# A change to a kernel

A Trainium2 kernel in raw Bass. Each change is traced through the code before it is run; then its result is given, and at the end why.

## The inputs

From the reference program:

~~~python
D_MODEL = 1024
BATCH = 1
SEQ = 128
DEPTH = 1
DEC_BATCH = 1
DEC_SEQ = 1024
PAST_LEN = 128
GRID_W = 64
MLA_HEADS = 4
MLA_NOPE = 128
MLA_ROPE = 64
MLA_QK = MLA_NOPE + MLA_ROPE
MLA_V = 128
Q_RANK = 512
KV_RANK = 256
ROPE_AXIS = MLA_ROPE // 2
ROPE_BASE = 10000.0
Q_BLOCK = 128
RET_HEADS = 4
RET_DK = 128
RET_DV = 128
RET_CHUNK = 128
IN_SIZES = (Q_RANK, KV_RANK, MLA_ROPE, RET_HEADS * RET_DK, RET_HEADS * RET_DK, RET_HEADS * RET_DV, RET_HEADS * RET_DV)
IN_DIM = Q_RANK + KV_RANK + MLA_ROPE + 2 * RET_HEADS * RET_DK + 2 * RET_HEADS * RET_DV
MIX_DIM = MLA_HEADS * MLA_V + RET_HEADS * RET_DV
PEER_HEADS = 8
PEER_QDIM = 256
PEER_HALF = PEER_QDIM // 2
N_KEYS = 128
N_EXPERTS = N_KEYS * N_KEYS
PEER_TOPK = 16
PEER_BLOCK = 128
EPS = 1e-6
kernel_name = "hybrid_mla_retention_peer_diffusion_step"
~~~

The reference program's inputs, by name, type and shape:

~~~text
x_prompt: float32 [1, 128, 1024]
x_sample: float32 [1, 1024, 1024]
c: float32 [1, 1024]
cache_ckv: float32 [1, 1, 128, 256]
cache_krope: float32 [1, 1, 128, 64]
state_ret: float32 [1, 1, 2, 4, 128, 128]
c_ctx: float32 [1024]
w_ada: float32 [1, 1024, 6144]
b_ada: float32 [1, 6144]
norm1_w: float32 [1, 1024]
w_in: float32 [1, 1024, 2880]
q_norm_w: float32 [1, 512]
w_uq: float32 [1, 512, 768]
kv_norm_w: float32 [1, 256]
w_ukv: float32 [1, 256, 1024]
q_head_norm_w: float32 [1, 192]
k_head_norm_w: float32 [1, 192]
ret_decay_logit: float32 [1, 2, 4]
ret_gn_w: float32 [1, 512]
w_out: float32 [1, 1024, 1024]
norm2_w: float32 [1, 1024]
w_pq: float32 [1, 1024, 2048]
sub_keys1: float32 [1, 128, 128]
sub_keys2: float32 [1, 128, 128]
u_table: float32 [1, 16384, 1024]
v_table: float32 [1, 16384, 1024]
~~~

## The kernel

This version passes the check below. Parts that the changes do not touch are left out, as marked.

~~~python
import numpy as np
import concourse.bass as bass
from concourse import mybir
from contextlib import ExitStack
F32 = mybir.dt.float32
F32R = mybir.dt.float32r
U16 = mybir.dt.uint16
U32 = mybir.dt.uint32
BF16 = mybir.dt.bfloat16
ALU = mybir.AluOpType
ACT = mybir.ActivationFunctionType
AX = mybir.AxisListType
P = 128
D = 1024
KD = D // P
TILES = 9
CTX = TILES
T = TILES * P
HEADS = 4
# ... lines 20 to 31 left out
N_KEYS = 128
N_EXPERTS = N_KEYS * N_KEYS
GROUP = 3
SPARSE = 3
DENSE_AT = SPARSE * P
# ... lines 37 to 42 stand in the diff
    j, i = np.meshgrid(np.arange(P), np.arange(P), indexing="ij")
    k_scale = np.float32(P ** -0.5)
    grid = np.zeros((P, 2, P), np.float32)
# ... lines 46 to 74 left out
        self.eng, self.sem, self.base, self.n = eng, sem, 0, 0
# ... lines 76 to 81 left out
def tiles_in_two_stages(eng, pre, post):
# ... lines 83 to 85 left out
    with eng.Fori(0, 3) as k:
# ... lines 87 to 93 left out
def use_of(t, slot):
    if isinstance(t, int):
        return t // 2
    return (t - slot) // 2
class Mem:
    def __init__(self, nc, stack):
        self.nc, self.stack = nc, stack
    def sb(self, name, shape, dt=F32):
        return self.stack.enter_context(self.nc.sbuf_tensor(name, shape, dt))
    def ps(self, name, shape, dt=F32):
        return self.stack.enter_context(self.nc.psum_tensor(name, shape, dt))
def stage_modulation(nc, sem, m, keep, a):
# ... lines 106 to 122 left out
        sem(x) for x in ("sig_done", "cond_ready", "row_full", "row_free", "rows_done"))
    cols_full, gate_full, gate_free = sem("cols_full"), sem("gate_full"), sem("gate_free")
    dve_a, act_a, lg_ready, ln_in, ln_out, rel_done = (
        sem(x) for x in ("dve_a", "act_a", "lg_ready", "ln_in", "ln_out", "rel_done"))
# ... lines 127 to 129 left out
    with nc.Block() as block:
        @block.sync
        def _(sp):
            sp.dma_start(cT[:], a["cT"]).then_inc(small_in, 16)
            sp.dma_start(sel[:], a["sel"]).then_inc(small_in, 16)
            sp.dma_start(nw[:], a["norm_cols"]).then_inc(small_in, 16)
            sp.dma_start(logit[:], a["decay_logit"].partition_broadcast(P)).then_inc(small_in, 16)
            sp.dma_start(keep.grid[:], a["grid"]).then_inc(const_in, 16)
            sp.dma_start(keep.cols[:], a["cols"]).then_inc(const_in, 16)
            with sp.Fori(0, CHUNKS // 2) as k:
                for s in range(2):
                    sp.wait_ge(row_full, k * 2 + s + 1)
                    sp.dma_start(wada[s][:], wv[:, :, bass.ds(k * 1024 + s * 512, 512)]).then_inc(ada_in[s], 16)
                    sp.wait_ge(row_free, k * 2 + s + 1)
                    sp.dma_start(brow[s][:], a["b_ada"][bass.ds(k * 1024 + s * 512, 512)].partition_broadcast(2)).then_inc(bias_in[s], 16)
            for q in range(2):
                sp.dma_start(keep.w_raw[q][:], w_in_v[:, 2 * q:2 * q + 2, 0:CHUNK]).then_inc(keep.w_in_in[q], 16)
        @block.tensor
        def _(pe):
            pe.sem_inc(row_full, 2)
# ... lines 150 to 177 left out
        def _(dve):
            link = Links(dve, dve_a)
            dve.sem_inc(row_free, 2)
# ... lines 181 to 197 left out
            link(nc.vector.tensor_scalar(keep.dec[:, 2:4, :], keep.dec[:, 2:4, :], float(P ** -0.5), None, ALU.mult))
            with dve.Fori(0, CHUNKS // 2) as k:
                for s in range(2):
# ... lines 201 to 205 left out
                    dve.sem_inc(row_free, 1)
            dve.wait_ge(cols_full, 1)
            pc = pcol[:].rearrange("p (n k c) -> p n k c", n=4, k=KD)
            for i in range(2):
                for cond in range(2):
                    nc.vector.scalar_tensor_tensor(out=keep.mod[:, 2 * i, cond, :], in0=pc[:, 2 * i, :, cond], scalar=1.0,
                                                   in1=nw[:, i, :], op0=ALU.add, op1=ALU.mult)
# ... lines 213 to 218 left out
        def _(act):
            act.wait_ge(small_in, 64)
            nc.scalar.activation(sig[:], cT[:], ACT.Sigmoid).then_inc(sig_done, 1)
            nc.scalar.activation(dk[:, 0, :], logit[:], ACT.Abs).then_inc(act_a, 1)
            act.wait_ge(act_a, 1)
            nc.scalar.activation(dk[:, 0, :], dk[:, 0, :], ACT.Exp, scale=-1.0).then_inc(ln_in, 1)
            act.wait_ge(ln_out, 1)
            nc.scalar.activation(dk[:, 4, :], dk[:, 1, :], ACT.Ln).then_inc(act_a, 1)
            act.wait_ge(lg_ready, 1)
            act.wait_ge(const_in, 32)
            for n, (dirn, col) in enumerate(((0, 0), (1, 1), (0, 2), (1, 3))):
                nc.scalar.activation(keep.dec[:, n, :], keep.log_decay[:, dirn * 4:dirn * 4 + 4], ACT.Exp, scale=keep.cols[:, col:col + 1])
            nc.scalar.activation(keep.cdec[:], keep.log_decay[:], ACT.Exp, scale=keep.cols[:, 5:6]).then_inc(rel_done, 1)
def stage_project(nc, sem, m, keep, a):
    CHUNKS, PARTS = IN_DIM // CHUNK, 4
    KP = KD // PARTS
# ... lines 235 to 241 left out
    pT = [m.ps(f"pT{i}", [P, KD, P]) for i in range(2)]
    pz = [m.ps(f"pz{i}", [P, 512]) for i in range(3)]
    raws = [xt[0][:].rearrange("p (k c) -> p k c", k=KD), xt[1][:].rearrange("p (k c) -> p k c", k=KD),
            xn[:].rearrange("p (k c) -> p k c", k=KD), hT[:]]
    flat = keep.pairsT[:].rearrange("p r t -> p (r t)")
# ... lines 247 to 253 stand in the diff
    whi_full, w_full, z_full, z_read, ctx_in, waited = (
        sem(x) for x in ("whi_full", "w_full", "z_full", "z_read", "ctx_in", "split_waited"))
    xv = a["x"].rearrange("(t p) d -> t p d", p=P)
    w_in_v = a["w_in"].rearrange("(k p) n -> p k n", p=P)
    w_hi, w_lo = keep.w_hi, keep.w_lo
    u_rows = keep.u_rows.rearrange("(j i) d -> j i d", i=P)
    def chunks(eng, body):
        body(0, 0)
        with eng.Fori(0, (CHUNKS - 1) // 2) as k:
            body(k * 2 + 1, 1)
            body(k * 2 + 2, 0)
    with nc.Block() as block:
        @block.sync
        def _(sp):
            for t in range(2):
                sp.dma_start(xt[t][:], xv[t]).then_inc(x_in[t], 16)
            sp.dma_start(keep.z1[:, CTX, Q_RANK:Q_RANK + KV_RANK], a["cache_ckv"]).then_inc(ctx_in, 16)
            sp.dma_start(keep.z1[:, CTX, Q_RANK + KV_RANK:Z_ATT], a["cache_krope"]).then_inc(ctx_in, 16)
            def load(c, q):
# ... lines 273 to 283 stand in the diff
                load(1, q)
            sp.wait_ge(h_full, TILES)
            with sp.Fori(1, CHUNKS - 1) as c:
                for t in range(TILES - 1):
                    load_keys(c, t)
                    if t % 2:
                        load(c + 1, t // 2)
# ... lines 291 to 298 stand in the diff
        def _(pool):
            def split(c, s):
                if not (isinstance(c, int) and c == 0):
                    pool.wait_ge(z_full, c * TILES)
                for q in range(PARTS):
                    part, raw = slice(q * KP, (q + 1) * KP), keep.w_raw[q % 2]
                    pool.wait_ge(keep.w_in_in[q % 2], c * (PARTS // 2 * 16) + (q // 2 * 16 + 16))
                    pool.sem_inc(waited, 1)
                    nc.gpsimd.tensor_copy(w_hi[s][:, part, :], raw[:]).then_inc(whi_full, 1)
                    pool.wait_ge(whi_full, c * PARTS + q + 1)
                    nc.gpsimd.tensor_sub(w_lo[s][:, part, :], raw[:], w_hi[s][:, part, :].bitcast(F32)).then_inc(w_full, 1)
            chunks(pool, split)
        @block.scalar
        def _(act):
            act.sem_inc(z_read, 3)
# ... lines 314 to 319 left out
            def modulated(t):
# ... lines 321 to 325 left out
                for k in range(KD):
                    last = nc.scalar.activation(hT[:, k, :], pT[t % 2][:, k, :], ACT.Identity, scale=keep.mod[:, 0, c, k:k + 1],
                                                bias=keep.mod[:, 1, c, k:k + 1])
                last.then_inc(mod_full, 1)
            def evict(c, t):
                act.wait_ge(z_full, (c + 1) * TILES + t + 1)
                bank = pz[t % 3]
                if isinstance(c, int) and c < 2:
                    nc.scalar.activation(keep.z1[:, t, c * CHUNK:(c + 1) * CHUNK], bank[:, 0:CHUNK], ACT.Copy).then_inc(z_read, 1)
                    return
                if isinstance(c, int):
                    nc.scalar.activation(keep.z1[:, t, 2 * CHUNK:Z_ATT], bank[:, 0:CHUNK - CUT], ACT.Copy)
                    wait_count(act, z_out[t % 3], t // 3 * 16)
                    nc.scalar.activation(zs[t % 3][:, 0:CUT], bank[:, CHUNK - CUT:CHUNK], ACT.Copy).then_inc(z_read, 1)
# ... lines 340 to 342 left out
                act.wait_ge(z_out[t % 3], c * 48 + (t // 3 * 16 - 96))
                nc.scalar.activation(zs[t % 3][:], bank[:, 0:CHUNK], ACT.Copy).then_inc(z_read, 1)
# ... lines 345 to 354 stand in the diff
                    squares(t + 1)
                modulated(t)
# ... lines 357 to 366 left out
            with act.Fori(3, CHUNKS) as c:
                late_chunk(c)
        @block.vector
        def _(dve):
            def normalised(t):
# ... lines 372 to 376 left out
                nc.vector.tensor_scalar(xn[:], xt[s][:], st[s][:, 2:3], None, ALU.mult).then_inc(xn_full, 1)
            normalised(0)
            for t in range(TILES):
                if t + 1 < TILES:
                    normalised(t + 1)
                dve.wait_ge(mod_full, t + 1)
# ... lines 383 to 396 stand in the diff
        @block.tensor
        def _(pe):
            pe.sem_inc(z_full, TILES)
            pe.sem_inc(turned, 4)
            def transposed(t):
                pe.wait_ge(xn_full, t + 1)
                wait_count(pe, mod_full, t - 1)
                for k in range(KD):
                    last = nc.tensor.transpose(pT[t % 2][:, k, :], xn[:, k * P:(k + 1) * P], keep.ident)
                last.then_inc(T_full, 1)
            def multiply(c, s, t):
                pe.wait_ge(z_read, c * TILES + t + 1)
                for k in range(KD):
                    for n, (h, w) in enumerate(((h_hi, w_hi), (h_hi, w_lo), (h_lo, w_hi))):
# ... lines 411 to 424 stand in the diff
                    transposed(0)
                pe.wait_ge(w_full, c * PARTS + PARTS)
# ... lines 427 to 435 left out
def stage_qkv(nc, sem, m, keep, a):
# ... lines 437 to 458 left out
    pcq = m.ps("pcq", [P, 4, P])
    pckv = m.ps("pckv", [P, 512])
    pq = m.ps("pq", [P, 2, 512])
    pkv = m.ps("pkv", [P, 2, 512])
    pf = [m.ps(f"pf{i}", [P, 4, P]) for i in range(2)]
    w_in, z_sq, z_rms, z_rec, ckvn_full = (sem(x) for x in ("qkv_w_in", "z_sq", "z_rms", "z_rec", "ckvn_full"))
    zT_full, cqT_full, ckvT_full, qkv_full, v_kept, qk_kept = (
        sem(x) for x in ("zT_full", "cqT_full", "ckvT_full", "qkv_full", "v_kept", "qk_kept"))
# ... lines 467 to 470 left out
    def is_ctx(t):
        return isinstance(t, int) and t == CTX
    with nc.Block() as block:
        def all_tiles(eng, pre, heads, project, post):
# ... lines 475 to 482 left out
            with eng.Fori(0, 3) as k:
# ... lines 484 to 492 left out
        nothing = lambda t, s: None
        @block.gpsimd
        def _(pool):
            def copy(t):
                if not (isinstance(t, int) and t == 0):
                    pool.wait_ge(zT_full, t)
                nc.gpsimd.tensor_copy(cq[:], keep.z1[:, t, 0:Q_RANK]).then_inc(cq_full, 1)
            copy(0)
            with pool.Fori(1, TILES) as t:
                copy(t)
        @block.sync
        def _(sp):
            sp.dma_start(w_uq[:], a["w_uq"].rearrange("(k p) n -> p k n", p=P)).then_inc(w_in, 16)
            sp.dma_start(w_ukv[:], a["w_ukv"].rearrange("(k p) n -> p k n", p=P)).then_inc(w_in, 16)
            sp.dma_start(qncol[:], a["q_norm_cols"]).then_inc(w_in, 16)
            sp.dma_start(kvn[:], a["kv_norm"].partition_broadcast(P)).then_inc(w_in, 16)
            sp.dma_start(wqh[:], a["q_head_norm"].partition_broadcast(P)).then_inc(w_in, 16)
            sp.dma_start(wkh[:], a["k_head_norm"].partition_broadcast(P)).then_inc(w_in, 16)
            sp.dma_start(rope[:], a["rope"]).then_inc(w_in, 16)
            sp.dma_start(a["out"][3][0, 0], keep.z1[:, 0, Q_RANK + KV_RANK:Z_ATT]).then_inc(cache_out, 16)
            sp.wait_ge(ckvn_full, 1)
            sp.dma_start(a["out"][2][0, 0], ckvn[:]).then_inc(cache_out, 16)
            sp.wait_ge(cache_out, 32)
        @block.scalar
        def _(act):
# ... lines 518 to 532 left out
            def project(t, s):
                act.wait_ge(qkv_full, t + 1)
                nc.scalar.activation(keep.v_sb[:, t].rearrange("p (b h v) -> p b h v", b=2, h=2),
                                     pkv[:].rearrange("p b (h c) -> p b h c", h=2)[:, :, :, P:2 * P], ACT.Copy).then_inc(v_kept, 1)
# ... lines 537 to 549 left out
            def post(t, s):
                if not is_ctx(t):
                    act.wait_ge(f0_full, t + 1)
                    nc.scalar.activation(keep.qTn[:, :, bass.ds(t * P, P)], pf[0][:], ACT.Copy).then_inc(f0_read, 1)
# ... lines 554 to 556 left out
                nc.scalar.activation(keep.kTr[:, :, bass.ds(t * P, P)], pf[0][:, 2:4, :], ACT.Copy).then_inc(f2_read, 1)
            all_tiles(act, pre, heads, project, post)
        @block.vector
        def _(dve):
            link = Links(dve, dve_c)
            dve.wait_ge(w_in, 112)
            def pre(t, s):
                z = keep.z1[:, t]
                if not is_ctx(t):
# ... lines 566 to 572 left out
                    nc.vector.scalar_tensor_tensor(out=ckvn[:], in0=z[:, Q_RANK:Q_RANK + KV_RANK], scalar=st[s][:, 6:7],
                                                   in1=kvn[:], op0=ALU.mult, op1=ALU.mult).then_inc(ckvn_full, 1)
# ... lines 575 to 590 left out
            def heads(t, s):
# ... lines 592 to 612 left out
                else:
                    for h in range(HEADS):
                        last = nc.vector.scalar_tensor_tensor(out=qn[:, h, :], in0=qs[:, h, :], scalar=hst[:, 2, h:h + 1],
                                                              in1=wqh[:], op0=ALU.mult, op1=ALU.mult)
# ... lines 617 to 626 left out
        def _(pe):
            pe.wait_ge(w_in, 112)
            def pre(t, s):
                if not is_ctx(t):
                    pe.wait_ge(ckvn_full, t + 1)
                if not (isinstance(t, int) and t == 0):
# ... lines 633 to 636 left out
                else:
                    pe.wait_ge(cq_full, t + 1)
                    for k in range(4):
                        nc.tensor.transpose(pcq[:, k, :], cq[:, k * P:(k + 1) * P], keep.ident)
                for k in range(2):
                    src = z[:, Q_RANK + k * P:Q_RANK + (k + 1) * P] if is_ctx(t) else ckvn[:, k * P:(k + 1) * P]
                    last = nc.tensor.transpose(pckv[:, k * P:(k + 1) * P], src, keep.ident)
# ... lines 644 to 656 left out
            def post(t, s):
                pe.wait_ge(qk_ready, t + 1)
                if not (isinstance(t, int) and t == 0):
                    pe.wait_ge(f2_read, t)
                    pe.wait_ge(f1_read, t)
                if not is_ctx(t):
                    for h in range(HEADS):
                        last = nc.tensor.transpose(pf[0][:, h, :], qn[:, h, 0:NOPE], keep.ident)
                    last.then_inc(f0_full, 1)
                for h in range(HEADS):
                    last = nc.tensor.transpose(pf[1][:, h, :], kn[:, h, :], keep.ident)
                last.then_inc(f1_full, 1)
                if not is_ctx(t):
                    pe.wait_ge(f0_read, t + 1)
                    for b in range(2):
                        nc.tensor.transpose(pf[0][:, b, :], qr[:, 2 * b:2 * b + 2, :].rearrange("p h c -> p (h c)"), keep.ident)
                for b in range(2):
                    last = nc.tensor.transpose(pf[0][:, 2 + b, :], kr[:, 2 * b:2 * b + 2, :].rearrange("p h c -> p (h c)"), keep.ident)
                last.then_inc(f2_full, 1)
            all_tiles(pe, pre, nothing, project, post)
def stage_attention(nc, sem, m, keep, a):
    KT = TILES
    qcn = m.sb("qcn", [P, HEADS, P])
    qcr = m.sb("qcr", [P, 2, P])
    probs = [m.sb(f"probs{i}", [P, KT * P]) for i in range(2)]
    pT_sb = m.sb("pT_sb", [P, KT, P])
# ... lines 683 to 689 stand in the diff
                         "o_full", "rec_done", "o_read"))
    def spans(t):
# ... lines 692 to 698 stand in the diff
                for h in range(HEADS):
                    if not (isinstance(t, int) and t == 0):
                        pool.wait_ge(s_full, (t - 1) * HEADS + h + 1)
                    if h % 2 == 0:
                        if not (isinstance(t, int) and t == 0):
                            pool.wait_ge(s_full, (t - 1) * HEADS + h + 2)
                        nc.gpsimd.tensor_copy(qcr[:, h // 2, :], keep.qTr[:, h // 2, bass.ds(t * P, P)])
                    nc.gpsimd.tensor_copy(qcn[:, h, :], keep.qTn[:, h, bass.ds(t * P, P)]).then_inc(q_full, 1)
            copy(0)
            copy(1)
            with pool.Fori(2, TILES) as t:
                copy(t)
        @block.tensor
        def _(pe):
            def scores(t, h):
                n = t * HEADS + h
                cuts, _, k0 = spans(t)
                pe.wait_ge(q_full, n + 1)
                if not (isinstance(n, int) and n == 0):
                    pe.wait_ge(s_read, n)
                r = slice((h % 2) * ROPE, (h % 2 + 1) * ROPE)
                for lo, hi in cuts:
# ... lines 721 to 729 stand in the diff
                    pe.wait_ge(pt_d, n)
# ... lines 731 to 736 stand in the diff
                order = [*range(4, kts), *range(min(4, kts))]
# ... lines 738 to 745 stand in the diff
                        scores(t, h + 1)
# ... lines 747 to 752 stand in the diff
                tile(t)
            tile(TILES - 1, more=False)
        @block.scalar
        def _(act):
            def exps(t, h):
# ... lines 758 to 760 left out
                nc.scalar.activation(probs[h % 2][:, 0:kts * P], ps_s[:, 0:kts * P], ACT.Exp, scale=SCALE, bias=sst[h % 2][:, 1:2],
                                     accum_out=sst[h % 2][:, 2:3]).then_inc(p_full, 1)
                act.wait_ge(p_full, n + 1)
                act.sem_inc(s_read, 1)
            def evict(t, h):
                n = t * HEADS + h
                _, kts, _ = spans(t)
                act.wait_ge(t_full, n + 1)
                if kts > 4:
# ... lines 770 to 782 stand in the diff
                tile(t)
            tile(TILES - 1, more=False)
        @block.vector
        def _(dve):
            def maxima(t, h):
                n = t * HEADS + h
                _, kts, _ = spans(t)
                dve.wait_ge(s_full, n + 1)
# ... lines 791 to 807 stand in the diff
                        maxima(t, h + 1)
                    elif more:
                        maxima(t + 1, 0)
                    evict(t, h)
            maxima(0, 0)
            tile(0)
            with dve.Fori(1, TILES - 1) as t:
                tile(t)
            tile(TILES - 1, more=False)
def wait_count(eng, sem, count):
    if not isinstance(count, int) or count > 0:
        eng.wait_ge(sem, count)
def stage_retention(nc, sem, m, keep, a):
# ... lines 821 to 843 left out
    bank_q, bank_k, bank_qf, bank_qb, bank_a, bank_s = (
        m.ps(f"bank_{x}", [P, HEADS, P]) for x in ("q", "k", "qf", "qb", "a", "s"))
    bank_o = [m.ps(f"bank_o{i}", [P, HEADS, P]) for i in range(2)]
# ... lines 847 to 849 left out
        sem(x) for x in ("qf_full", "qb_full", "kf_full", "ret_qT", "ret_kT", "ret_qfT", "ret_qbT"))
    t1_full, t2_full, a_full, aT_full, o_full, st_full, sf_next, sig_full, sg_full = (
        sem(x) for x in ("ret_t1", "ret_t2", "ret_a", "ret_aT", "ret_o", "ret_st", "sf_next", "gate_sig", "gate_silu"))
    decays_full, waited = sem("decays_full"), sem("aggr_waited")
    var_full, std_full, mix_done, dve_d, fin_full, st_out = (
        sem(x) for x in ("ret_var", "ret_std", "ret_mix", "ret_dve", "fin_full", "st_out"))
    zd = keep.z_dram
    LINKS = 3
    with nc.Block() as block:
        @block.sync
        def _(sp):
            sp.dma_start(s_b[:, TILES - 1, :], a["state"][:, 1].rearrange("p h v -> p (h v)")).then_inc(s_in, 16)
            sp.dma_start(s_f[:], a["state"][:, 0].rearrange("p h v -> p (h v)")).then_inc(s_in, 16)
            sp.dma_start(gn[:], a["gn"].partition_broadcast(P)).then_inc(g_in, 16)
            sp.dma_start(chunk[:], a["chunk"]).then_inc(s_in, 16)
            for n in range(TILES - 2):
                if n >= 2:
                    sp.wait_ge(sb_upd, n - 1)
                sp.dma_start(kv[n % 2][:].rearrange("p a c -> p (a c)"), zd[TILES - 1 - n][:, HV:3 * HV]).then_inc(kv_in[n % 2], 16)
            def load(t, s):
                if not (isinstance(t, int) and t < 2):
                    sp.wait_ge(st_full, t - 1)
                    sp.wait_ge(sb_upd, TILES - 1)
                    sp.wait_ge(sg_full, t * 2 - 2)
                sp.dma_start(zt[s][:].rearrange("p a h c -> p (a h c)"), zd[t]).then_inc(z_in[s], 16)
            tiles_in_two_stages(sp, load, lambda t, s: None)
            sp.dma_start(keep.w_out[:], a["w_out"].rearrange("(k p) n -> p k n", p=P)).then_inc(keep.w_out_in, 16)
            sp.wait_ge(fin_full, 2)
            for d in range(2):
                sp.dma_start(a["out"][4][0, 0, d].rearrange("h k v -> k h v"), s_fin[:, d].rearrange("p (h v) -> p h v", h=HEADS)).then_inc(st_out, 16)
            sp.wait_ge(st_out, 32)
# ... lines 881 to 969 left out
        def _(act):
            act.wait_ge(s_in, 48)
            for n in range(8):
                last = nc.scalar.activation(decays[:, n, :], chunk[:, C_RELF + n // 4, :], ACT.Exp, scale=keep.log_decay[:, n:n + 1])
            last.then_inc(decays_full, 1)
            def pre(t, s):
                act.wait_ge(z_in[s], use_of(t, s) * 16 + 16)
                wait_count(act, mix_done, t)
                nc.scalar.activation(sg[s][:], zt[s][:, 3].rearrange("p h c -> p (h c)"), ACT.Sigmoid).then_inc(sig_full, 1)
                act.wait_ge(t1_full, t + 1)
                wait_count(act, a_full, t)
                nc.scalar.activation(qT[:], bank_q[:], ACT.Copy).then_inc(qT_full, 1)
                act.wait_ge(t2_full, t + 1)
                wait_count(act, o_full, t - 1)
                nc.scalar.activation(qfT[s][:], bank_qf[:], ACT.Copy).then_inc(qfT_full, 1)
            def post(t, s):
                act.wait_ge(var_full, t + 1)
                nc.scalar.activation(rs[:, 0, :], mv[:, :, 1], ACT.Sqrt, bias=keep.cols[:, 4:5]).then_inc(std_full, 1)
            tiles_in_two_stages(act, pre, post)
        @block.vector
        def _(dve):
            link = Links(dve, dve_d)
            dve.sem_inc(mix_done, 1)
            dve.sem_inc(sf_next, 1)
# ... lines 994 to 1021 left out
            def post(t, s):
# ... lines 1023 to 1027 left out
                dve.sem_inc(waited, 1)
# ... lines 1029 to 1049 left out
                nc.vector.tensor_mul(keep.mix[:, t, HV:2 * HV], on[:].rearrange("p h c -> p (h c)"), sg[s][:]).then_inc(mix_done, 1)
# ... lines 1051 to 1053 left out
def stage_scores(nc, sem, m, keep, a):
# ... lines 1055 to 1078 left out
    pT = m.ps("pT2", [P, KD, P])
# ... lines 1080 to 1092 left out
        sem(x) for x in ("mx_full", "mt_full", "mT_full", "po_full", "xt2_in", "x1_full", "x1_out", "ss2", "rms2", "rec2", "xn2_full"))
    ht_full, hs_full, h2_out, psc_full, sc_full, dve_t, e_in, e_out, pairs_full, pt_full, pairs_read, gated, idxf_full, step_full, hot_full, picked = (
        sem(x) for x in ("ht_full", "hs_full", "h2_out", "psc_full", "sc_full", "topk_dve", "e_in", "e_out",
                         "pairs_full", "pairsT_full", "pairs_read", "gated", "idxf_full", "step_full", "hot_full", "picked"))
# ... lines 1097 to 1100 left out
    with nc.Block() as block:
        @block.sync
        def _(sp):
# ... lines 1104 to 1108 left out
            def tile(t):
                if not (isinstance(t, int) and t == 0):
                    sp.wait_ge(x1_out, t * 16)
                    sp.wait_ge(xn_full, t)
                    sp.sem_inc(waited, 1)
# ... lines 1114 to 1137 left out
        def _(pool):
            pool.sem_inc(picked, 2)
            nc.gpsimd.tensor_copy(iota16[:], keep.grid[:, C_IOTA, 0:TOPK])
            nc.gpsimd.tensor_copy(starts[:], keep.cols[:, 6:6 + TOPK]).then_inc(e_in, 1)
            def mix_rows(t):
                wait_count(pool, mt_full, t)
                nc.gpsimd.tensor_copy(mx[:], keep.mix[:, t, :]).then_inc(mx_full, 1)
# ... lines 1145 to 1169 left out
        def _(pe):
            pe.sem_inc(pt_full, 1)
# ... lines 1172 to 1187 left out
            def transpose_h(t):
                pe.wait_ge(xn_full, t + 1)
                pe.wait_ge(mT_full, min(t + 2, TILES) if isinstance(t, int) else t + 2)
# ... lines 1191 to 1201 left out
            def pairs_to_columns(t):
                pe.wait_ge(pairs_full, t + 1)
                pe.wait_ge(mT_full, min(t + 4, TILES) if isinstance(t, int) else t + 4)
# ... lines 1205 to 1235 left out
        def _(act):
            def mix_columns(t):
                act.wait_ge(mt_full, t + 1)
                wait_count(act, po_full, t)
                nc.scalar.activation(mT[:], pT[:], ACT.Copy).then_inc(mT_full, 1)
            def norm(t):
# ... lines 1242 to 1246 left out
                nc.scalar.activation(xn[:], x1[:], ACT.Copy, scale=st[:, 2:3]).then_inc(xn_full, 1)
# ... lines 1248 to 1255 left out
            def keep_scores(t):
                act.wait_ge(psc_full, t + 1)
                wait_count(act, e_in, t + 1)
                nc.scalar.activation(sc[:], psc[:], ACT.Copy).then_inc(sc_full, 1)
# ... lines 1260 to 1262 left out
            def before():
# ... lines 1264 to 1266 left out
                for n in range(0, 2 * G, 2):
                    act.wait_ge(wc_full, n + 1)
                    nc.scalar.activation(wc[:, (n % 2) * 4:(n % 2) * 4 + 4, n // 2, :], psc[:, 4 * (n % 4):4 * (n % 4) + 4, :], ACT.Copy).then_inc(wc_read_a, 1)
# ... lines 1270 to 1282 left out
        def _(dve):
            link = Links(dve, dve_t)
            dve.sem_inc(pairs_read, 1)
# ... lines 1286 to 1293 left out
            def first_sort(t):
                dve.wait_ge(sc_full, t + 1)
                dve.sem_inc(waited, 1)
# ... lines 1297 to 1299 left out
            def second_sort(t):
# ... lines 1301 to 1307 left out
                dve.sem_inc(waited, 1)
                sixteen_best(cand, cand2, best, sel, PEER_HEADS)
            def weights(t):
# ... lines 1311 to 1328 left out
                nc.vector.tensor_tensor(pairs[:, 2], pairs[:, 2], sums[:, 1, :].unsqueeze(2).to_broadcast([P, PEER_HEADS, TOPK]), ALU.mult).then_inc(pairs_full, 1)
                dve.wait_ge(pt_full, t + 2)
                nc.vector.tensor_copy(keep.pairsT[:, :, bass.ds(t * P, P)], pT[:, 0:3, :]).then_inc(pairs_read, 1)
            def sixteen_best(x, rest, values, where, groups):
# ... lines 1333 to 1335 left out
                dve.sem_inc(waited, 1)
# ... lines 1337 to 1341 left out
                dve.sem_inc(waited, 1)
# ... lines 1343 to 1345 left out
                dve.sem_inc(waited, 1)
# ... lines 1347 to 1370 left out
class WeightSteps:
# ... lines 1372 to 1376 left out
        self.nc, self.keep, self.banks, self.base = nc, keep, banks, base
# ... lines 1378 to 1390 left out
        nc, keep = self.nc, self.keep
# ... lines 1392 to 1408 left out
    def scalar(self, act, n, s):
# ... lines 1410 to 1412 left out
        self.nc.scalar.activation(out.rearrange("p j b -> p b j"), self.pw[s % self.banks][:], ACT.Copy).then_inc(self.pw_read, 1)
    def store(self, eng, block):
        wait_count(eng, self.stored, block * 16)
        eng.sem_inc(self.wt_free, 1)
        eng.wait_ge(self.pw_read, block * self.PER_BLOCK + (self.PER_BLOCK + self.banks))
        eng.dma_start(self.keep.w_dram[block + self.base // BLOCK], self.wt[:, block % 2]).then_inc(self.stored, 16)
def stage_weights(nc, sem, m, keep, a):
# ... lines 1420 to 1427 left out
    part_done, idx_full, idx_done, rows_full, rows_read = (
        sem(x) for x in ("part_done", "idx_full", "idx_done", "h_rows_full", "h_rows_read"))
# ... lines 1430 to 1435 left out
    with nc.Block() as block:
        @block.vector
        def _(dve):
            def link(ins, n):
                ins.then_inc(part_done, 1)
                dve.wait_ge(part_done, n)
            w.keys(dve)
            shares = keep.pairsT[:, 2, DENSE_AT:T]
            nc.vector.tensor_copy(keep.index, keep.pairsT[:, 0:2, DENSE_AT:T])
            link(nc.vector.tensor_copy(keep.parts[:, 0, :], shares), 1)
            link(nc.vector.tensor_sub(rest[:], shares, keep.parts[:, 0, :]), 2)
            link(nc.vector.tensor_copy(keep.parts[:, 1, :], rest[:]), 3)
            link(nc.vector.tensor_sub(rest[:], rest[:], keep.parts[:, 1, :]), 4)
            link(nc.vector.tensor_copy(keep.parts[:, 2, :], rest[:]), 5)
            dve.wait_ge(idx_full, 1)
            tiles = lambda r: p_idx[:, r, 0:DENSE_AT].rearrange("p (s k) -> p s k", s=SPARSE)
            nc.vector.tensor_copy(keep.shares, tiles(2))
            nc.vector.tensor_copy(keep.dots, tiles(0)).then_inc(idx_done, 1)
            dve.wait_ge(idx_done, 1)
            nc.vector.scalar_tensor_tensor(out=keep.experts.bitcast(U32), in0=tiles(1), scalar=float(N_KEYS), in1=keep.dots,
                                           op0=ALU.mult, op1=ALU.add).then_inc(idx_done, 1)
            steps(dve, lambda n, s: w.vector(dve, n, s))
        @block.tensor
        def _(pe):
            pe.sem_inc(w.pw_full, 2)
            for r in range(3):
                for s in range(SPARSE):
                    last = nc.tensor.transpose(p_idx[:, r, s * P:(s + 1) * P], keep.pairsT[:, r, s * P:(s + 1) * P], keep.ident)
            last.then_inc(idx_full, 1)
            for s in range(SPARSE):
                pe.wait_ge(h_in[s], 16)
                wait_count(pe, rows_read, s)
                for k in range(KD):
                    last = nc.tensor.transpose(p_h[:, k, :], hs[s][:, k, :], keep.ident)
                last.then_inc(rows_full, 1)
            steps(pe, lambda n, s: w.tensor(pe, n, s))
        @block.scalar
        def _(act):
            act.sem_inc(w.wt_free, 1)
            act.sem_inc(w.pw_read, w.banks)
            for s in range(SPARSE):
                act.wait_ge(rows_full, s + 1)
                nc.scalar.activation(keep.h_rows[:, s, :], p_h[:].rearrange("p k c -> p (k c)"), ACT.Copy).then_inc(rows_read, 1)
            steps(act, lambda n, s: w.scalar(act, n, s))
        @block.sync
        def _(sp):
            for s in range(SPARSE):
                sp.dma_start(hs[s][:], keep.h2_dram[:, :, s * P:(s + 1) * P]).then_inc(h_in[s], 16)
            w.store(sp, 0)
            with sp.Fori(1, BLOCKS) as b:
                w.store(sp, b)
            sp.wait_ge(w.stored, 16 * BLOCKS)
def stage_experts(nc, sem, m, keep, a):
# ... lines 1489 to 1491 left out
    SLOTS = 2
# ... lines 1493 to 1500 left out
    w = WeightSteps(nc, sem, m, keep, 1, "next", GT, keep.pairsT[:, 2, DENSE_AT:DENSE_AT + N_KEYS * WeightSteps.B // 2].bitcast(BF16))
# ... lines 1502 to 1504 left out
    rows = [[m.sb(f"rows{s}{i}", [P, D]) for i in range(SLOTS)] for s in range(SPARSE)]
# ... lines 1506 to 1509 left out
    h_in, u_in, v_in, w_in = sem("h_in"), pair("u_in"), pair("v_in"), sem("w_load")
    rows_in = [[sem(f"rows_in{s}{i}") for i in range(SLOTS)] for s in range(SPARSE)]
    rows_used, rows_gelu, sums_done, xs_in, sparse_mul, sparse_full, sparse_out = (
        sem(x) for x in ("rows_used", "rows_gelu", "sums_done", "xs_in", "sparse_mul", "sparse_full", "sparse_out"))
    x1_in, y_out = [sem(f"x1_in{i}") for i in range(GROUP)], [sem(f"y_out{i}") for i in range(GROUP)]
    h_hi_full, h_lo_full, uhi_full, ulo_full, vhi_full, vlo_full, a_full, gelu_full, g_full, ghi_full, glo_full, y_step, y_mul, y_full = (
        sem(x) for x in ("h_hi_full", "h_lo_full", "uhi_full", "ulo_full", "vhi_full", "vlo_full", "a_full", "gelu_full",
                         "g_full", "ghi_full", "glo_full", "y_step", "y_mul", "y_full"))
# ... lines 1518 to 1520 left out
        both = lambda n, j, s: (pre(n, j, s), late(n, j, s) if late else None)
# ... lines 1522 to 1554 left out
    with nc.Block() as block:
        @block.sync
        def _(sp):
            def load(n, j, s):
                wait_count(sp, ulo_full, n - 1)
                sp.dma_start(u_raw[s][:], a["uT"][j]).then_inc(u_in[s], 16)
                wait_count(sp, vlo_full, n - 1)
                sp.dma_start(v_raw[s][:], a["v"][j]).then_inc(v_in[s], 16)
# ... lines 1563 to 1586 left out
        def _(act):
            act.sem_inc(w.wt_free, 1)
            act.sem_inc(w.pw_read, w.banks)
            def split(n, j, s):
                act.wait_ge(u_in[s], used(n, s) * 16 + 16)
                wait_count(act, a_full, n - 1)
                nc.scalar.activation(u_hi[s][:], u_raw[s][:], ACT.Copy).then_inc(uhi_full, 1)
            def split_v(n, j, s):
                act.wait_ge(v_in[s], used(n, s) * 16 + 16)
                wait_count(act, y_step, n)
                nc.scalar.activation(v_hi[s][:], v_raw[s][:], ACT.Copy).then_inc(vhi_full, 1)
# ... lines 1598 to 1608 left out
        def _(pool):
# ... lines 1610 to 1619 left out
            def gather(n):
                g, j = divmod(n, J)
                for s in range(SPARSE):
                    wait_count(pool, rows_used, (n - SLOTS) * SPARSE + s + 1)
                    at = bass.IndirectOffsetOnAxis(ap=keep.experts[:, s, j:j + 1].bitcast(U32), axis=0)
                    pool.indirect_dma_start(rows[s][n % SLOTS][:], None, (keep.u_rows, v_rows)[g], at).then_inc(rows_in[s][n % SLOTS], 16)
# ... lines 1626 to 1647 left out
        def _(dve):
            dve.sem_inc(g_full, 1)
# ... lines 1650 to 1663 left out
            def dots(j):
                for s in range(SPARSE):
                    slot = rows[s][j % SLOTS]
                    dve.wait_ge(rows_in[s][j % SLOTS], 16 * (j // SLOTS + 1))
                    nc.vector.tensor_tensor_reduce(out=slot[:], in0=slot[:], in1=keep.h_rows[:, s, :], op0=ALU.mult, op1=ALU.add,
                                                   scale=1.0, scalar=0.0, accum_out=keep.dots[:, s, j:j + 1]).then_inc(rows_used, 1)
            def sums(j):
                n = j + J
                for s in range(SPARSE):
                    slot, total, share = rows[s][n % SLOTS], keep.h_rows[:, s, :], keep.shares[:, s, j:j + 1]
                    dve.wait_ge(rows_in[s][n % SLOTS], 16 * (n // SLOTS + 1))
                    if j == 0:
                        nc.vector.tensor_scalar(total, slot[:], share, None, ALU.mult).then_inc(rows_used, 1)
                    else:
                        dve.wait_ge(rows_used, (n - 1) * SPARSE + s + 1)
                        nc.vector.scalar_tensor_tensor(out=total, in0=slot[:], scalar=share, in1=total, op0=ALU.mult, op1=ALU.add).then_inc(rows_used, 1)
# ... lines 1680 to 1707 left out
        def _(pe):
            pe.sem_inc(w.pw_full, 2)
            pe.sem_inc(y_step, 1)
            for g in range(GROUPS):
# ... lines 1712 to 1721 left out
                def up(n, j, s):
# ... lines 1723 to 1727 left out
                    for hi in (True, False):
                        if not hi:
                            pe.wait_ge(glo_full, n + 1)
                        for i in range(GROUP):
                            part = (g_hi if hi else g_lo)[s][:, i * P:(i + 1) * P]
# ... lines 1733 to 1741 left out
def build(nc, a, debug=None):
    with ExitStack() as stack:
        top = Mem(nc, stack)
        keep = Keep()
        def run(stage):
            taken = []
            def sem(name):
                taken.append(nc.alloc_semaphore(name=name))
                return taken[-1]
# ... lines 1751 to 1754 left out
        keep.grid = top.sb("grid", [P, 2, P])
        keep.ident = keep.grid[:, C_IDENT, :]
        keep.cols = top.sb("cols", [P, 6 + TOPK])
        keep.mod = top.sb("mod", [P, 4, 2, KD])
        keep.gate = top.sb("gate", [P, 2, 2, D])
        spare = keep.gate[:, 0].rearrange("p c d -> p (c d)").bitcast(BF16)
        keep.index = spare[:, 0:2 * DENSE].rearrange("p (r t) -> p r t", r=2)
        keep.parts = spare[:, 2 * DENSE:5 * DENSE].rearrange("p (r t) -> p r t", r=3)
        keep.dec = top.sb("dec", [P, 4, HEADS])
        keep.cdec = top.sb("cdec", [P, 8])
        keep.log_decay = top.sb("log_decay", [P, 8])
        keep.pairsT = top.sb("pairsT", [P, 3, T])
        keep.experts, keep.dots, keep.shares = (keep.pairsT[:, r, 0:DENSE_AT].rearrange("p (s k) -> p s k", s=SPARSE) for r in range(3))
        keep.z_dram = nc.dram_tensor("z_spill", [TILES, P, Z_RET], F32).ap()
        keep.x1_dram = nc.dram_tensor("x1_spill", [TILES, P, D], F32).ap()
        keep.h2_dram = nc.dram_tensor("h2_spill", [P, KD, T], F32).ap()
        keep.w_dram = nc.dram_tensor("weights_spill", [DENSE // BLOCK, P, N_KEYS, BLOCK], F32).ap()
        keep.u_rows = nc.dram_tensor("u_rows", [N_EXPERTS, D], F32).ap()
        keep.w_in_in = [stack.enter_context(nc.semaphore(f"w_in_in{c}")) for c in range(2)]
        keep.w_out_in = stack.enter_context(nc.semaphore("w_out_in"))
        with ExitStack() as s1:
            m1 = Mem(nc, s1)
            keep.mix = m1.sb("mix", [P, TILES, D])
# ... lines 1778 to 1792 left out
                keep.v_sb = m2.sb("v_sb", [P, TILES + 1, HEADS * P])
# ... lines 1794 to 1804 left out
        keep.h_rows = top.sb("h_rows", [P, SPARSE, D])
# ... lines 1806 to 1842 left out
~~~

## The check

Each version is built for the chip and then run in the instruction-level simulator with its race detector on. The run must end, and the outputs must be finite and agree with the reference within bounds. A version can fail by a data race, a semaphore race, a deadlock, NaN or inf, wrong values, a read of memory that it has not written, or a refusal by the build. The simulator fills memory that was never written with NaN and refuses most reads of bytes that still belong to an earlier tile.

## Change 1, to the kernel above

~~~diff
--- before.py
+++ after.py
@@ -37,6 +37,7 @@
 DENSE = T - DENSE_AT
 BLOCK = 16
 NEG = -3.0e38
+EARLY_ROWS = 64
 C_IDENT, C_IOTA = range(2)
 C_RELF, C_RELB, C_MASKF, C_MASKB = range(4)
 def grid_constants():
@@ -247,7 +248,7 @@
     rows = [flat[:, i * D:(i + 1) * D] for i in range(2)]
     u_in, row_out = [sem(f"rows_u_in{i}") for i in range(4)], [sem(f"row_out{i}") for i in range(2)]
     turned, rows_read = sem("rows_turned"), sem("rows_read")
-    PAIR, SHARE = 2, 2 * (TILES - 1)
+    SHARE, SLOTS = TILES - 1, 2
     x_in, z_out = [sem(f"x_in{i}") for i in range(2)], [sem(f"z_out{i}") for i in range(3)]
     ss_done, rms_done, rstd_done, xn_full, T_full, mod_full, hi_full, h_full = (
         sem(x) for x in ("ss_done", "rms_done", "rstd_done", "xn_full", "T_full", "mod_full", "proj_hi_full", "h_full"))
@@ -273,11 +274,9 @@
                 sp.wait_ge(w_full, c * PARTS + q - 1)
                 sp.dma_start(keep.w_raw[q % 2][:], w_in_v[:, q * KP:(q + 1) * KP, bass.ds(c * CHUNK, CHUNK)]).then_inc(keep.w_in_in[q % 2], 16)
             def load_keys(c, t):
-                for n in range(PAIR):
-                    m = (c - 1) * SHARE + (t * PAIR + n)
-                    slot = t % 2 * PAIR + n
-                    sp.wait_ge(turned, m + 1)
-                    sp.dma_start(raws[slot], a["uT"][m]).then_inc(u_in[slot], 16)
+                m = (c - 1) * SHARE + t
+                sp.wait_ge(turned, m + 1)
+                sp.dma_start(raws[t % 4], a["uT"][m]).then_inc(u_in[t % 4], 16)
             for q in range(2, PARTS):
                 load(0, q)
             for q in range(PARTS):
@@ -291,8 +290,8 @@
             for t in range(TILES - 1):
                 load_keys(CHUNKS - 1, t)
             sp.wait_ge(ctx_in, 32)
-            for i in range(PAIR):
-                sp.wait_ge(row_out[i], 16 * N_KEYS // PAIR)
+            for i in range(SLOTS):
+                sp.wait_ge(row_out[i], 16 * EARLY_ROWS // SLOTS)
             for i in range(3):
                 sp.wait_ge(z_out[i], 16 * 3 * (CHUNKS - 2))
         @block.gpsimd
@@ -345,10 +344,9 @@
                 act.wait_ge(z_read, c * TILES + t + 4)
                 act.dma_start(keep.z_dram[t][:, bass.ds(c * CHUNK - Z_ATT, CHUNK)], zs[t % 3][:]).then_inc(z_out[t % 3], 16)
             def store_rows(c, t):
-                for n in range(PAIR):
-                    m = (c - 1) * SHARE + (t * PAIR + n)
-                    act.wait_ge(rows_read, m + 3)
-                    act.dma_start(u_rows[m], rows[n]).then_inc(row_out[n], 16)
+                m = (c - 1) * SHARE + t
+                act.wait_ge(rows_read, m + 3)
+                act.dma_start(u_rows[m], rows[t % SLOTS]).then_inc(row_out[t % SLOTS], 16)
             squares(0)
             for t in range(TILES):
                 if t + 1 < TILES:
@@ -383,14 +381,13 @@
                 nc.vector.tensor_copy(h_hi[t][:], hT[:]).then_inc(hi_full, 1)
                 dve.wait_ge(hi_full, t + 1)
                 nc.vector.tensor_sub(h_lo[t][:], hT[:], h_hi[t][:].bitcast(F32)).then_inc(h_full, 1)
-            dve.sem_inc(rows_read, PAIR)
+            dve.sem_inc(rows_read, SLOTS)
             def read_rows(c):
                 for t in range(TILES - 1):
-                    for n in range(PAIR):
-                        m = (c - 1) * SHARE + (t * PAIR + n)
-                        dve.wait_ge(turned, m + 5)
-                        wait_count(dve, row_out[n], ((c - 1) * (TILES - 1) + t) * 16)
-                        nc.vector.tensor_copy(rows[n], pT[n][:].rearrange("p k c -> p (k c)")).then_inc(rows_read, 1)
+                    m, n = (c - 1) * SHARE + t, t % SLOTS
+                    dve.wait_ge(turned, m + 5)
+                    wait_count(dve, row_out[n], ((c - 1) * (SHARE // SLOTS) + t // SLOTS) * 16)
+                    nc.vector.tensor_copy(rows[n], pT[n][:].rearrange("p k c -> p (k c)")).then_inc(rows_read, 1)
             read_rows(1)
             with dve.Fori(2, CHUNKS) as c:
                 read_rows(c)
@@ -411,14 +408,12 @@
                         last = nc.tensor.matmul(pz[t % 3][:, 0:CHUNK], h[t][:, k, :], w[s][:, k, :], start=k == n == 0, stop=k == KD - 1 and n == 2)
                 last.then_inc(z_full, 1)
             def turn_rows(c, t):
-                for n in range(PAIR):
-                    m = (c - 1) * SHARE + (t * PAIR + n)
-                    slot = t % 2 * PAIR + n
-                    pe.wait_ge(u_in[slot], ((c - 1) * 4 + (t // 2 + 1)) * 16)
-                    pe.wait_ge(rows_read, m + 1)
-                    for k in range(KD):
-                        last = nc.tensor.transpose(pT[n][:, k, :], raws[slot][:, k, :], keep.ident)
-                    last.then_inc(turned, 1)
+                m = (c - 1) * SHARE + t
+                pe.wait_ge(u_in[t % 4], ((c - 1) * (SHARE // 4) + (t // 4 + 1)) * 16)
+                pe.wait_ge(rows_read, m + 1)
+                for k in range(KD):
+                    last = nc.tensor.transpose(pT[t % SLOTS][:, k, :], raws[t % 4][:, k, :], keep.ident)
+                last.then_inc(turned, 1)
             def chunk(c, s):
                 first = isinstance(c, int)
                 if first:
@@ -683,7 +678,14 @@
     sst = [m.sb(f"sst{i}", [P, 4]) for i in range(2)]
     ps_s = m.ps("ps_s", [P, 3 * 512])
     ps_t = m.ps("ps_t", [P, 12, P])
-    ps_o = m.ps("ps_o", [P, P])
+    ps_o = ps_t[:, 11, :]
+    raws = [m.sb(f"key_cols{i}", [P, KD, P]) for i in range(4)]
+    rows = [m.sb(f"key_rows{i}", [P, KD, P]) for i in range(2)]
+    pU = m.ps("pU", [P, KD, P])
+    HALF = KD // 2
+    u_in, row_out = [sem(f"keys_in{i}") for i in range(4)], [sem(f"keys_out{i}") for i in range(2)]
+    turned_a, turned_d, rows_a, rows_d = sem("keys_turned_act"), sem("keys_turned_dve"), sem("keys_rows_act"), sem("keys_rows_dve")
+    u_rows = keep.u_rows.rearrange("(j i) d -> j i d", i=P)
     SCALE = QK ** -0.5
     q_full, s_full, s_read, max_done, bias_done, p_full, t_full, pt_a, pt_d, o_full, rec_done, o_read = (
         sem(x) for x in ("q_full", "s_full", "s_read", "max_done", "bias_done", "p_full", "pt_full", "pt_act", "pt_dve",
@@ -692,7 +694,38 @@
         if isinstance(t, int) and t == 0:
             return [(0, P)], 1, 0
         return [(0, 512), (512, 1024), (1024, KT * P)], KT, 1
+    def has_rows(t):
+        return not (isinstance(t, int) and t == 0)
+    def row_block(t, h, x):
+        return (t - 1) * 8 + (2 * h + x)
     with nc.Block() as block:
+        @block.sync
+        def _(sp):
+            def load(t, h, x):
+                b, slot = row_block(t, h, x), h % 2 * 2 + x
+                sp.wait_ge(turned_a, b + 1)
+                sp.dma_start(raws[slot][:], a["uT"][b + EARLY_ROWS]).then_inc(u_in[slot], 16)
+            def store(t, h, x):
+                b = row_block(t, h, x)
+                sp.wait_ge(rows_a, b + 1)
+                sp.wait_ge(rows_d, b + 1)
+                sp.dma_start(u_rows[b + EARLY_ROWS], rows[x][:].rearrange("p k c -> p (k c)")).then_inc(row_out[x], 16)
+            def four(t, part, stores=True):
+                for h in (part * 2, part * 2 + 1):
+                    for x in range(2):
+                        load(t, h, x)
+                        if stores:
+                            store(t - 1 + part, 2 - part * 2 + h % 2, x)
+            four(1, 0, stores=False)
+            four(1, 1)
+            with sp.Fori(2, TILES) as t:
+                four(t, 0)
+                four(t, 1)
+            for h in (2, 3):
+                for x in range(2):
+                    store(TILES - 1, h, x)
+            for x in range(2):
+                sp.wait_ge(row_out[x], 16 * (N_KEYS - EARLY_ROWS) // 2)
         @block.gpsimd
         def _(pool):
             def copy(t):
@@ -721,9 +754,20 @@
                     nc.tensor.matmul(ps_s[:, lo:hi], qcn[:, h, :], keep.kTn[:, h, k0 * P + lo:k0 * P + hi], start=True, stop=False)
                     last = nc.tensor.matmul(ps_s[:, lo:hi], qcr[r, h // 2, :], keep.kTr[r, h // 2, k0 * P + lo:k0 * P + hi], start=False, stop=True)
                 last.then_inc(s_full, 1)
+            def turn_half(t, h, x, q):
+                if not has_rows(t):
+                    return
+                b, slot = row_block(t, h, x), h % 2 * 2 + x
+                if q == 0:
+                    pe.wait_ge(u_in[slot], ((t - 1) * 2 + (h // 2 + 1)) * 16)
+                wait_count(pe, (rows_d, rows_a)[q], b)
+                for k in range(q * HALF, (q + 1) * HALF):
+                    last = nc.tensor.transpose(pU[:, k, :], raws[slot][:, k, :], keep.ident)
+                last.then_inc((turned_d, turned_a)[q], 1)
             def values(t, h):
                 n = t * HEADS + h
                 _, kts, k0 = spans(t)
+                turn_half(t, h, 0, 0)
                 pe.wait_ge(p_full, n + 1)
                 if not (isinstance(n, int) and n == 0):
                     pe.wait_ge(pt_a, n)
@@ -731,6 +775,8 @@
                 for k in range(kts):
                     last = nc.tensor.transpose(ps_t[:, k, :], probs[h % 2][:, k * P:(k + 1) * P], keep.ident)
                 last.then_inc(t_full, 1)
+                turn_half(t, h, 0, 1)
+                turn_half(t, h, 1, 0)
                 pe.wait_ge(pt_a, n + 1)
                 if not (isinstance(n, int) and n == 0):
                     pe.wait_ge(o_read, n)
@@ -738,8 +784,9 @@
                 for k in order:
                     if k == 0:
                         pe.wait_ge(pt_d, n + 1)
-                    last = nc.tensor.matmul(ps_o[:], pT_sb[:, k, :], keep.v_sb[:, k0 + k, h * P:(h + 1) * P], start=k == order[0], stop=k == order[-1])
+                    last = nc.tensor.matmul(ps_o, pT_sb[:, k, :], keep.v_sb[:, k0 + k, h * P:(h + 1) * P], start=k == order[0], stop=k == order[-1])
                 last.then_inc(o_full, 1)
+                turn_half(t, h, 1, 1)
             def tile(t, more=True):
                 for h in range(HEADS):
                     if h < HEADS - 1:
@@ -747,6 +794,7 @@
                     elif more:
                         scores(t + 1, 0)
                     values(t, h)
+            pe.sem_inc(turned_a, 4)
             scores(0, 0)
             tile(0)
             with pe.Fori(1, TILES - 1) as t:
@@ -770,13 +818,21 @@
                     nc.scalar.activation(pT_sb[:, 4:kts, :], ps_t[:, 4:kts, :], ACT.Copy).then_inc(pt_a, 1)
                 else:
                     act.sem_inc(pt_a, 1)
+            def keep_rows(t, h, x):
+                if has_rows(t):
+                    b = row_block(t, h, x)
+                    act.wait_ge(turned_a, b + 5)
+                    wait_count(act, row_out[x], ((t - 1) * HEADS + h) * 16)
+                    nc.scalar.activation(rows[x][:, HALF:KD, :], pU[:, HALF:KD, :], ACT.Copy).then_inc(rows_a, 1)
             def tile(t, more=True):
                 for h in range(HEADS):
                     evict(t, h)
+                    keep_rows(t, h, 0)
                     if h < HEADS - 1:
                         exps(t, h + 1)
                     elif more:
                         exps(t + 1, 0)
+                    keep_rows(t, h, 1)
             exps(0, 0)
             tile(0)
             with act.Fori(1, TILES - 1) as t:
@@ -791,17 +847,25 @@
                 nc.vector.reduce_max(sst[h % 2][:, 0:1], ps_s[:, 0:kts * P], AX.X).then_inc(max_done, 1)
                 dve.wait_ge(max_done, n + 1)
                 nc.vector.tensor_scalar(sst[h % 2][:, 1:2], sst[h % 2][:, 0:1], -SCALE, None, ALU.mult).then_inc(bias_done, 1)
+            def keep_rows(t, h, x):
+                if has_rows(t):
+                    b = row_block(t, h, x)
+                    dve.wait_ge(turned_d, b + 1)
+                    wait_count(dve, row_out[x], ((t - 1) * HEADS + h) * 16)
+                    nc.vector.tensor_copy(rows[x][:, 0:HALF, :], pU[:, 0:HALF, :]).then_inc(rows_d, 1)
             def evict(t, h):
                 n = t * HEADS + h
                 _, kts, _ = spans(t)
+                keep_rows(t, h, 0)
                 dve.wait_ge(t_full, n + 1)
                 if not (isinstance(n, int) and n == 0):
                     dve.wait_ge(o_full, n)
                 nc.vector.tensor_copy(pT_sb[:, 0:min(4, kts), :], ps_t[:, 0:min(4, kts), :]).then_inc(pt_d, 1)
                 nc.vector.reciprocal(sst[h % 2][:, 3:4], sst[h % 2][:, 2:3]).then_inc(rec_done, 1)
+                keep_rows(t, h, 1)
                 dve.wait_ge(rec_done, n + 1)
                 dve.wait_ge(o_full, n + 1)
-                nc.vector.tensor_scalar(keep.mix[:, t, h * P:(h + 1) * P], ps_o[:], sst[h % 2][:, 3:4], None, ALU.mult).then_inc(o_read, 1)
+                nc.vector.tensor_scalar(keep.mix[:, t, h * P:(h + 1) * P], ps_o, sst[h % 2][:, 3:4], None, ALU.mult).then_inc(o_read, 1)
             def tile(t, more=True):
                 for h in range(HEADS):
                     if h < HEADS - 1:
~~~

### Trace

1. The hunks, in order.
- `EARLY_ROWS = 64`.
- stage_project: `SHARE, SLOTS = 8, 2`. One key block per (c, t) in `load_keys`, `turn_rows`, `read_rows`, `store_rows`. Slots `raws[t % 4]`, `pT[t % 2]`, `rows[t % 2]`. New counts on `u_in` and `row_out`, and a new final wait.
- stage_attention memory: `ps_o` becomes `ps_t[:, 11, :]`. New PSUM `pU`, SBUF `raws` x4 and `rows` x2, ten new semaphores.
- New SP block loads `uT[64..127]` and stores `u_rows[64..127]`.
- PE: `turn_half` four times per `values`, and `pe.sem_inc(turned_a, 4)`.
- ACT and DVE: `keep_rows` copy half of `pU` each.

2. stage_project counts. IN_DIM is 2880. The old wait `16 * N_KEYS // PAIR` needs 128 = (CHUNKS-1)*16, so CHUNKS = 9 and CHUNK = 320. Now m = (c-1)*8 + t runs 0..63, matching EARLY_ROWS.
- `row_out[i]`: 32 stores each, 512 = 16*64//2.
- `u_in[t % 4]`: c=1, t=0 waits 16, t=4 waits 32, c=2, t=0 waits 48, c=8, t=7 waits (14+2)*16 = 256, the 16th load of slot 3.
- Load m waits `turned >= m+1`. With the seed of 4 this means turn m-4, the last reader of that slot, is done.
- `rows_read >= m+1` with seed 2 means read m-2, the last reader of `pT[t % 2]`, is done.
- DVE's `row_out[n]` count ((c-1)*4 + t//2)*16 is the number of earlier stores on that slot: 0 at m=0, 16 at m=2, 496 at m=63.
- Store m waits `rows_read >= m+3`, which is read m. The lines calling `turn_rows` and `store_rows` are left out; their signatures are unchanged.

3. PSUM space in stage_attention. `ps_s` is 1536 fp32 = 3 banks, `ps_t` is 12*128 fp32 = 3 banks, `pU` is 1024 fp32 = 2 banks. The total is 16384 bytes, exactly 8 banks. `pU[:, 0:4]` is one bank (DVE's half) and `pU[:, 4:8]` the other (ACT's half). SBUF grows by 6*4 KiB = 24 KiB per partition. The allocations alive around this stage are partly left out, so the total cannot be formed.

4. Does `ps_o` now collide inside its bank? The third bank of `ps_t` holds slices 8..11. Slice 8 is written by the ninth probs transpose (kts = 9) and read by ACT's copy of `ps_t[:, 4:kts, :]`. Slice 11 is written by the value matmuls and read by DVE's `tensor_scalar`. The Trainium skill, page "PSUM — Partial Sum Buffer", states that two engines on one bank and quadrant collide even at disjoint columns, so each pair needs an order.
- Matmuls(n) against ACT copy(n): `pe.wait_ge(pt_a, n + 1)` closes it.
- DVE read(n) against matmuls: `o_full >= n+1` before, `o_read >= n` on the next trip.
- DVE read(n-1) against ACT copy(n): ACT waits `t_full >= n+1`, raised by the transposes(n), so this reduces to the next pair.
- DVE read of `ps_o`(n-1) against the transposes(n), which write slice 8: PE waits on `p_full >= n+1`, `pt_a >= n`, `pt_d >= n`. `pe.wait_ge(o_read, n)` comes only after the transposes. A chain has to be found.

5. Chains for that pair. DVE order is maxima(n), evict(n-1) (ending in the `o_read` instruction), maxima(n+1), evict(n).
- `p_full >= n+1` follows exps(n), which follows `bias_done` of maxima(n). That precedes evict(n-1) on DVE and does not cover its tail.
- `pt_d >= n` is the copy early in evict(n-1), also before the `ps_o` read.
- The new `turn_half(t, h, 0, 0)` opens `values` with `rows_d >= b`. For n=5 (t=1, h=1), b = 2, so DVE's keep_rows of block 1 is done. That is `keep_rows(1, 0, 1)` in evict(4), which stands before `dve.wait_ge(o_full, n + 1)` and the `tensor_scalar` on `ps_o`.
- `scores(n+1)`, issued between values(n-1) and values(n), waits `q_full` and `s_read >= n+1`. That is exps(n) again.
None of these follows the `o_read` instruction of trip n-1.

6. First trip where this matters. For t=0, kts = 1 and only slice 0 is transposed. At n=4 (t=1, h=0) the transposes write slices 0..8, while DVE's read of slice 11 from evict(3) has no order against them. Here b = 0, so `wait_count(pe, rows_d, 0)` emits nothing. ACT's chain to `p_full >= 5` passes through `bias_done` of maxima(4), which DVE issues before evict(3). The missing order holds for every n from 4 to 35. The bytes are disjoint, so this is a bank conflict: TensorE write against VectorE read, all 128 partitions. ACT's read of slice 8 is likewise unordered against that DVE read. Before the change `ps_o` had a bank of its own.

7. Accumulation bits. Transposes into slice 8 clear the bank's bits, but all of them precede the group on PE. The group's first matmul has `start=k == order[0]`. The `turn_half` calls write `pU` banks only, and the group is not interrupted.

8. Key-block indices in attention. b = (t-1)*8 + 2h + x runs 0..63, and slot = b % 4. `u_in[slot]` waits ((t-1)*2 + h//2 + 1)*16: 16 for b=0, 32 for b=4, 256 for b=63. Load b waits `turned_a >= b+1` with seed 4, so the q=1 turn of b-4 is done. The q=0 turn precedes it on PE, where matmuls complete in order. Stores: part 0 gives store(t-1, 2+h%2), part 1 gives store(t, h%2), both block b-4. The tail stores 60..63. Each `row_out[x]` ends at 32*16 = 512.

9. `pU` and `rows` hand-over. Turn q=0 of b waits `rows_d >= b` and q=1 waits `rows_a >= b`, so each half has been read. DVE waits `turned_d >= b+1`, ACT `turned_a >= b+5`. Both wait `row_out[x] >= (b//2)*16`, the store of b-2. The store waits for both halves. Every byte of `rows[x]` is written before it is stored.

10. Deadlock? SP order is load 0..3, load 4, store 0, load 5, store 1. Load 4 needs turn 0 q=1, which needs only `u_in`. keep_rows of block 2 needs store 0, which needs load 4 issued and keeps of block 0. Store b-2 sits behind load b+2, which needs turn_a of b-2, already done. On DVE, keep_rows(h,0) needs the turn opening `values`, and keep_rows(h,1) the turn after `t_full`, which needs `rows_d` from keep_rows(h,0). On ACT, keep_rows(h,1) follows exps(n+1), whose scores PE issues after `turn_half(t, h, 1, 1)`; that turn needs keep_rows(h,0) of ACT. No cycle forms.

11. Semaphore seeds. `pe.sem_inc(turned_a, 4)` precedes all PE increments. ACT's waits ask for b+5, above the seed, and SP's first four waits are met by it. Each DMA semaphore has one transfer in flight, since its consumer waits before the next issue is released.

12. Weighing. Counts, coverage of all 128 blocks and PSUM space close. SBUF space stays unknown. The one fault found is structural: from n=4 on, the transpose into `ps_t[:, 8, :]` and DVE's read of `ps_t[:, 11, :]` share a bank with no semaphore between them. The forecast is a data race reported as a PSUM bank conflict. It would pass only if the detector goes by bytes rather than banks.

Verdict before the run: it fails with a data race (chance of passing: 30 in 100).

### Result

The version failed with a data race.

~~~text
PsumBankConflict: PSUM bank conflict (core 0): PE WRITE(ps_t) and the earlier DVE READ(ps_t) both use PSUM bank 5, partitions 0-31, and nothing orders them: the earlier instruction is DVE instruction #440 and engine PE is only synchronized with DVE instructions through #438.
Prior Instruction I-4263 : DVE TensorScalarPtr wait:S[o_full]>=4 out=[dt.float32@mix_set+384:[[9216, 128], [1, 128]]] in=[dt.float32@ps_t_set+1408:[[1536, 128], [1, 128]], dt.float32@sst1_set+3:[[4, 128], [1, 1]]] op0=AluOpType.mult reverse0=False op1=AluOpType.bypass reverse1=False apply_transpose=False is_tensor_scalar_addr=False is_scalar_tensor_tensor=False is_tensor_tensor_scan=False negate_second_output=False  update:S[o_read]++1
Current Instruction I-3605 :  PE Matmult out=[dt.float32@ps_t_set+1024:[[1536, 128], [1, 128]]] in=[dt.float32@grid_set:[[256, 128], [1, 128]], dt.float32@probs0_set+1024:[[1152, 128], [1, 128]]] start_tensor_calc=True stop_tensor_calc=True is_transpose=True tile_size=(128, 128) tile_position=(0, 0)  update:S[pt_full]++1
~~~

## Trying a fix

Step 6 found this. The transpose at `ps_t` offset 1024, reading `probs0` at 1024, is slice 8 of n=4. The earlier DVE read at 1408, waiting `o_full` >= 4, is evict(3) on slice 11. Both use bank 5; `o_read` must precede the transposes.

~~~diff
--- before.py
+++ after.py
@@ -773,4 +773,5 @@
                     pe.wait_ge(pt_a, n)
                     pe.wait_ge(pt_d, n)
+                    pe.wait_ge(o_read, n)
                 for k in range(kts):
                     last = nc.tensor.transpose(ps_t[:, k, :], probs[h % 2][:, k * P:(k + 1) * P], keep.ident)
@@ -779,6 +780,4 @@
                 turn_half(t, h, 1, 0)
                 pe.wait_ge(pt_a, n + 1)
-                if not (isinstance(n, int) and n == 0):
-                    pe.wait_ge(o_read, n)
                 order = [*range(4, kts), *range(min(4, kts))]
                 for k in order:
~~~

With `o_read` >= n ahead of the transposes, DVE's read of trip n-1 precedes the write of slice 8 and, through `t_full`, ACT's read of it. The matmuls stay behind the same wait. No deadlock forms: evict(n-1) needs only scores(n), the turns and the values of trip n-1, all earlier on PE. The remaining risk is a later fault, since the run stopped at n=4, before any key block was turned in attention. Chance of passing: 87 in 100.

The patched version passed the check.

The run confirms the moved wait; the patched version was not run on a chip. The patch cures the fault but gives up the overlap of slices 0 to 7 with VectorE's tail. Two forecast claims are false. "before any key block was turned in attention": block 0's q=0 turn precedes the n=4 transposes on PE. "evict(n-1) needs only": from t = 1, `keep_rows` also needs SP's stores through `row_out`, without a cycle.

## Why change 1 failed

The rule agrees with the Trainium skill, page "PSUM — Partial Sum Buffer": two engines on one bank and quadrant collide even at disjoint columns. By that page a chip raises `PSUM_COLLISION` and may read wrong data if the two overlap. Before the change the late wait sufficed, because `ps_o = m.ps("ps_o", [P, P])` stood beside `ps_s` and `ps_t`, which fill three whole banks each, so no transpose wrote its bank.

The trace in hindsight. Steps 4 to 6 decided it, and the order that they find missing is missing. One reason in step 6 is false: `wait_count(pe, rows_d, b)` does emit a wait at n=4, since `t` comes from `pe.Fori` there and `b` is no Python int. The count is 0 on that trip, so the wait orders nothing. Step 10 is false in two places, though no deadlock was reported. PE issues `scores` of trip n+1 before `values` of trip n, so before `turn_half(t, h, 1, 1)` and not after it. The q=1 turn of block 0 needs more than `u_in`, since it stands behind the waits on `p_full`, `pt_a` and `pt_d` in `values`, and in the patched version behind `o_read` too. Step 11's "Each DMA semaphore has one transfer in flight" is too wide: it fails for `ctx_in`, which takes two DMAs back to back and one wait of 32; it holds for `u_in` and `row_out`. Step 2 rested on left-out calls of `turn_rows` and `store_rows`, step 3 on left-out allocations, and steps 5 and 6 on the left-out waits of `exps`; the message bears out the missing order at n=4. The results settle that the detector goes by banks and that the space fits, since the version built.

To carry over. When a PSUM tile is folded into a spare slice of another tensor, list every access to that 2 KiB bank in the same 32-partition quadrants, and check that any two by different engines, reads included, are ordered. Here the wait on the reader had to come before the first write to the bank that followed, not only before the write to that slice.
